# A change to a kernel

A Trainium2 kernel in Tile. Each change is traced through the code before it is run; then its result is given, and at the end why.

## The inputs

From the reference program:

~~~python
D_MODEL = 1024
BATCH = 1
SEQ = 256
DEPTH = 1
CHUNK = 64
HG_HEADS = 8
HG_DK = 64
HG_DV = 64
HG_WIDTH = HG_HEADS * HG_DK
CONV_WIDTH = 512
CONV_K = 3
N_BRANCH = 2
PEER_HEADS = 8
PEER_NKEYS = 128
PEER_N = PEER_NKEYS * PEER_NKEYS
PEER_QDIM = 256
PEER_HALF = PEER_QDIM // 2
PEER_TOPK = 16
PEER_BLOCK = 128
EPS = 1e-6
IN_SPLITS = [HG_WIDTH] * 4 + [CONV_WIDTH] * 3 + [N_BRANCH * D_MODEL]
IN_COLS = sum(IN_SPLITS)
DEPTH_2 = 2
HEAD_DIM = 64
SB_HEADS = 8
SB_WIDTH = SB_HEADS * HEAD_DIM
POOL_WINDOWS = (2, 4, 8, 16)
POOL_WIDTH = D_MODEL // 2
POOL_GROUP = POOL_WIDTH // len(POOL_WINDOWS)
EVEN_IN = 3 * SB_WIDTH + POOL_WIDTH
EVEN_MIX = SB_WIDTH + POOL_WIDTH
MOBA_HEADS = D_MODEL // HEAD_DIM
MOBA_WIDTH = MOBA_HEADS * HEAD_DIM
MOBA_BLOCK = 256
MOBA_TOPK = 3
MOBA_QCHUNK = 16
Q_BLOCK = 128
D_FF = 2816
N_EVEN = (DEPTH_2 + 1) // 2
N_ODD = DEPTH_2 // 2
RMS_EPS = 1e-6
_drawn_inputs = setup_inputs
def setup_inputs(seed=0):
    out = dict(first_inputs(seed))
    for name, value in second_inputs(seed + 1).items():
        if name != "x":
            out[name + "_2"] = value
    return out
def setup_inputs(seed=0):
    import zlib
    import numpy as np
    out = dict(_drawn_inputs(seed))
    spreads = {}
    factors = {'hg_lb_logits': 3.942, 'hg_out_norm_g': 3.575, 'norm_ffn_g': 2.842}
    for name, (base, spread) in spreads.items():
        noise = np.random.default_rng([zlib.crc32(name.encode()), seed]).standard_normal(out[name].shape)
        drawn = base * np.exp(spread * noise) if base else spread * noise
        out[name] = __import__('jax').numpy.asarray(drawn.astype(out[name].dtype))
    for name, factor in factors.items():
        out[name] = (out[name] * factor).astype(out[name].dtype)
    return out
~~~

## The kernel

This version passes the check below. Parts that the changes do not touch are left out, as marked.

~~~python
from contextlib import ExitStack
import numpy as np
import concourse.bacc as bacc
import concourse.bass as bass
import concourse.tile as tile
from concourse import mybir
from concourse.bass_utils import run_bass_kernel_spmd
F32 = mybir.dt.float32
F32R = mybir.dt.float32r
I32 = mybir.dt.int32
U32 = mybir.dt.uint32
U8 = mybir.dt.uint8
AF = mybir.ActivationFunctionType
# ... lines 14 to 20 stand in the diff
KD = D // P
EPS = 1e-6
CB = 8
LEVELS = (4, 8, 16, 32)
BASE = 4
# ... lines 26 to 33 stand in the diff
GAINS = ("norm_mix_g", "norm_ffn_g", "norm_ffn1_2_0", "norm_mix_2_0", "norm_ffn2_2_0",
         "norm_ffn1_2_1", "norm_mix_2_1", "norm_ffn2_2_1", "norm_final_2", "norm_final_g")
VCOLS = {n: i * KD for i, n in enumerate(GAINS)}
_c = len(GAINS) * KD
for _n, _w in (("lb", 8), ("hg_g", 4), ("conv", 12), ("pscale", 4)):
# ... lines 39 to 41 left out
class Net:
    def __init__(self, tc, A, out):
        self.tc, self.nc, self.A, self.out = tc, tc.nc, A, out
        self.order = []
        self.raws, self.his, self.los = {}, {}, {}
        self.c = -1
# ... lines 48 to 56 stand in the diff
            return
        self.raws[i] = self.rawp.tile([P, CB * P], F32, name="raw")
        self.nc.sync.dma_start(self.raws[i], self.A["w"][i])
    def split_hi(self, i):
        if i in self.his or i >= NCHUNK:
            return
        self.load_chunk(i)
        self.his[i] = self.hip.tile([P, CB * P], F32R, name="whi")
        self.nc.scalar.copy(self.his[i], self.raws[i])
    def split_lo(self, i):
# ... lines 67 to 73 stand in the diff
            self.pre(c)
        for i in range(c, c + self.NHI):
            self.split_hi(i)
            self.split_lo(i - 1 if c else i)
        for i in range(c + self.NHI, c + self.NLO + self.NRAW):
# ... lines 79 to 86 stand in the diff
            while s[2] > 0:
                cost = next(s[0], "end")
                if cost == "end":
                    self.sides.remove(s)
                    break
# ... lines 92 to 97 left out
    def hook(self, c, fn):
        self.hooks.append((c, fn))
    def side(self, g, n=1):
        self.sides.append([g, n, 0])
    def drain_sides(self):
        for s in self.sides:
            for _ in s[0]:
                pass
        self.sides = []
# ... lines 107 to 120 left out
        mm(out, wh, xh, start=start, stop=False, skip_group_check=True)
        mm(out, wh, xl, start=False, stop=False, skip_group_check=True)
        mm(out, wl, xh, start=False, stop=stop, skip_group_check=True)
    def pair(self, specs, xh=None, xl=None, nk=KD, pool=None):
        xh = self.xh if xh is None else xh
        xl = self.xl if xl is None else xl
        ps = (pool or self.acc).tile([P, 2, T], F32, name="acc" if pool is None else "sm")
# ... lines 128 to 132 left out
    def tokmajor(self, name, m):
        mm = self.nc.tensor.matmul
        pss = [self.acc.tile([P, 512], F32, name="acc") for _ in range(2)]
        for k in range(KD):
            wh, wl = self.blk(name, k, m, 4)
            for t in range(2):
                xh = self.xh[:, k, t * P:(t + 1) * P]
# ... lines 140 to 144 left out
    def units(self, us):
        for mm, ev in us:
# ... lines 147 to 149 left out
            self.waiting.append(lambda ps=ps, ev=ev: ev(ps))
            if self.norm_pending and self.c - self.first_c < 4:
                continue
            if self.norm_pending:
# ... lines 154 to 156 left out
                def step():
# ... lines 158 to 167 left out
        self.waiting = []
# ... lines 169 to 177 left out
    def stat_k(self, k):
# ... lines 179 to 186 left out
        elif k == 0:
            self.ssum = self.sqp.tile([P, T], F32, name="ssum", bufs=1)
            nc.scalar.activation(self.ssum, xk, AF.Square)
        else:
            sq = self.sqp.tile([P, T], F32, name="sq")
            nc.scalar.activation(sq, xk, AF.Square)
            nc.gpsimd.tensor_tensor(self.ssum, self.ssum, sq, op=ALU.add)
    def rsqrt_a(self, v, w, scale, mul=None):
# ... lines 195 to 197 left out
        nc.vector.tensor_scalar(a, v, scale, EPS if mul is None else 0.0, op0=ALU.mult, op1=ALU.add)
# ... lines 199 to 213 left out
        ps = self.sm.tile([P, 512], F32, name="sm")
# ... lines 215 to 239 left out
    def norm_bcast(self):
        nc = self.nc
        ps = self.sm.tile([P, 2, T], F32, name="sm")
# ... lines 243 to 248 left out
        if self.Rc1 is not None:
            r1 = self.sqp.tile([P, T], F32, name="r1", bufs=1)
            nc.vector.tensor_copy(r1, ps[:, 1, :])
            def rescale():
                for k in range(KD):
                    nc.vector.scalar_tensor_tensor(self.x[:, k, :], self.x[:, k, :], self.gmid[:, k:k + 1],
                                                   r1, op0=ALU.mult, op1=ALU.mult)
# ... lines 256 to 258 left out
        self.nc.vector.tensor_tensor(out, ps, self.R2, op=ALU.mult)
    def split(self, hi, lo, src):
        self.nc.scalar.copy(hi, src)
        self.nc.vector.tensor_tensor(lo, src, hi, op=ALU.subtract)
# ... lines 263 to 283 left out
    def finish_last(self, i, alpha):
        nc = self.nc
        V, S = nc.vector, nc.scalar
# ... lines 287 to 297 left out
        self.last = [self.sqp.tile([P, T], F32, name=n, bufs=1) for n in ("r1", "R")]
# ... lines 299 to 304 left out
    def final(self):
        nc = self.nc
        V, S, G, mm = nc.vector, nc.scalar, nc.gpsimd, nc.tensor.matmul
        ps = self.sm.tile([P, 512], F32, name="sm")
# ... lines 309 to 314 left out
        ps = self.sm.tile([P, 2, T], F32, name="sm")
        self.bcast(ps[:, 0, :], r)
        R = self.sqp.tile([P, T], F32, name="R", bufs=1)
        V.tensor_copy(R, ps[:, 0, :])
        for i in range(4):
            s = slice(2 * i, 2 * i + 2)
            if i < 3:
                V.tensor_tensor(self.x[:, s, :], self.x[:, s, :],
                                R[:, None, :].to_broadcast([P, 2, T]), op=ALU.mult)
            else:
                for k in (6, 7):
                    G.tensor_tensor(self.x[:, k, :], self.x[:, k, :], R, op=ALU.mult)
            o = self.out[2 * i * P:(2 * i + 2) * P, :].rearrange("(k p) t -> p k t", p=P)
            (nc.sync if i < 3 else nc.scalar).dma_start(o, self.x[:, s, :])
    def out_tail(self, name, ks, sl, first, alpha, gcol):
        for i in range(KD // 2):
            for j, k in enumerate(ks):
                for m in (2 * i, 2 * i + 1):
                    self.acc_mm(name, k, m, sl(k), first and j == 0, j == len(ks) - 1)
            self.finish(i, alpha, gcol)
    def run(self, first=0, last=99):
        nc, tc = self.nc, self.tc
        pool = tc.tile_pool
        with pool(name="base", bufs=1) as base, pool(name="sqp", bufs=2) as self.sqp, \
                pool(name="small", bufs=2) as self.small, \
# ... lines 340 to 346 stand in the diff
            self.x = base.tile([P, KD, T], F32, name="x")
            self.xh = base.tile([P, KD, T], F32R, name="xh")
            self.xl = base.tile([P, KD, T], F32R, name="xl")
            self.vec = base.tile([P, NV], F32, name="vec")
# ... lines 351 to 357 stand in the diff
            for i in range(self.NRAW):
                if i > 2:
                    self.load_chunk(i)
                    continue
                self.raws[i] = self.rawp.tile([P, CB * P], F32, name="raw")
                for j in range(2):
                    if i < 2:
                        k = slice(4 * i + 2 * j, 4 * i + 2 * j + 2)
# ... lines 366 to 372 stand in the diff
            nc.vector.memset(self.hsel, 0.0)
            nc.vector.memset(self.hsel[0:64, 0:1], 1.0)
            nc.vector.memset(self.hsel[64:128, 1:2], 1.0)
            for i in range(self.NHI):
                if i > 2:
                    self.split_hi(i)
                    continue
                self.his[i] = self.hip.tile([P, CB * P], F32R, name="whi")
                self.los[i] = self.lop.tile([P, CB * P], F32R, name="wlo")
                for j in range(2):
                    if i < 2:
                        for k in (4 * i + 2 * j, 4 * i + 2 * j + 1):
                            self.norm_k(k, self.gain(GAINS[first]))
                    h = slice(j * hw, j * hw + hw)
                    nc.scalar.copy(self.his[i][:, h], self.raws[i][:, h])
                    nc.vector.tensor_tensor(self.los[i][:, h], self.raws[i][:, h], self.his[i][:, h],
                                            op=ALU.subtract)
            self.norm_pending, self.first_c = True, 1
            for c in range(4):
                for k in (2 * c, 2 * c + 1):
                    self.hook(c, lambda k=k: self.stat_k(k))
            lb = self.lower_bound(base)
            self.hook(4, lambda: next(lb, None))
            self.hook(5, lambda: next(lb, None))
            self.gmid = self.gain("norm_final_g")
            self.gnext = base.tile([P, KD], F32, name="gnext")
            nc.gpsimd.tensor_tensor(self.gnext, self.gmid, self.gain("norm_ffn1_2_0"), op=ALU.mult)
            stages = [
                lambda g: self.mixer1(g), lambda g: self.peer(g),
                lambda g: self.ffn("a0", g), lambda g: self.even(g), lambda g: self.ffn("b0", g),
                lambda g: self.ffn("a1", g), lambda g: self.odd(g), lambda g: self.ffn("b1", g)]
            for i, st in enumerate(stages):
                if i > last:
                    break
                if i < first:
# ... lines 408 to 410 left out
            if last < 90:
                for _ in self.norm_steps():
                    pass
                self.drain_sides()
                for k in range(KD):
                    nc.sync.dma_start(self.out[k * P:(k + 1) * P, :], self.x[:, k, :])
                return
# ... lines 418 to 429 stand in the diff
                self.tc.tile_pool(name="ffa" + tag, bufs=8) as ap:
            ah = {}
            def ev(f, ps):
                gu = wp.tile([P, 2, T], F32, name="gu")
# ... lines 434 to 437 left out
                def high():
                    nc.vector.tensor_tensor(s, s, gu[:, 1, :], op=ALU.mult)
                    nc.scalar.copy(hi, s)
                def low():
                    nc.vector.tensor_tensor(lo, s, hi, op=ALU.subtract)
# ... lines 443 to 446 left out
                else:
                    self.hook(self.c + 1, high)
                    self.hook(self.c + 2, low)
            def down(k):
                for m in range(KD):
                    self.acc_mm("down" + tag, k, m, ah[k], k == 0, False)
            tail = 4
            nxt = 0
            for f in range(FF):
# ... lines 456 to 458 left out
                while nxt < min(f - 2, FF - tail - 1) and nxt in ah:
# ... lines 460 to 463 left out
            while nxt < FF - tail:
                down(nxt)
                nxt += 1
            self.out_tail("down" + tag, range(FF - tail, FF), lambda k: ah[k], False, 0.5, gcol)
    def mixer1(self, gcol):
        nc = self.nc
        V, S = nc.vector, nc.scalar
        with self.tc.tile_pool(name="m1", bufs=1) as p1, self.tc.tile_pool(name="m1t", bufs=2) as tp:
            ctx = ExitStack()
            ph = ctx.enter_context(self.tc.tile_pool(name="m1h", bufs=1))
            inner = ExitStack()
            pe = inner.enter_context(self.tc.tile_pool(name="m1e", bufs=2))
            big = lambda n, d=F32, f=4, p=p1: p.tile([P, f, T], d, name=n)
            pr, su, kk, qq = (big(n, p=ph) for n in ("pr", "su", "kk", "qq"))
            v = p1.tile([P, 2, 512], F32, name="v")
            gates = big("gates", F32, 16)
            hg, cbt = big("hg"), big("cb")
            u = p1.tile([P, 4, T + 2], F32, name="u")
# ... lines 482 to 490 stand in the diff
            def ev_f(i, ps):
                s = slice(2 * i, 2 * i + 2)
                self.mulR(pr[:, s, :], ps)
                nc.scalar.activation(pr[:, s, :], pr[:, s, :], AF.Sigmoid)
                yield
                for c in (2 * i, 2 * i + 1):
                    V.tensor_scalar(pr[:, c, :], pr[:, c, :], self.lbt[:, 1, c:c + 1],
                                    self.lbt[:, 0, c:c + 1], op0=ALU.mult, op1=ALU.add)
                yield
                V.tensor_scalar(kk[:, s, :], pr[:, s, :], -1.0, 1.0, op0=ALU.mult, op1=ALU.add)
# ... lines 501 to 506 left out
            def ev_v(ps):
                for t in range(2):
                    nc.scalar.activation(v[:, t, :], ps[t], AF.Copy, scale=self.Rc[:, t:t + 1])
# ... lines 510 to 555 left out
            self.drain_sides()
# ... lines 557 to 576 left out
        nc, V = self.nc, self.nc.vector
# ... lines 578 to 590 left out
    def hgrn(self, ph, qp, E, pr, su, kk, qq, v, masks, oT, hg, late, outs):
        nc = self.nc
        V, S, G, mm = nc.vector, nc.scalar, nc.gpsimd, nc.tensor.matmul
        cols = 4 * T
        flat = lambda t: t.rearrange("p a t -> p (a t)")
# ... lines 596 to 598 left out
        maskf = E[:, 0].rearrange("p a t -> p (a t)")[:, 0:(len(LEVELS) + 1) * P]
# ... lines 600 to 640 left out
        def two_banks(shape):
            return [self.sm.tile(shape, F32, name="sm") for _ in range(2)]
# ... lines 643 to 673 left out
        for li, c in enumerate(levels):
# ... lines 675 to 681 left out
            elif c == 64:
                for t in range(2):
                    ps = two_banks([P, 4, 64])
                    for h in range(8):
                        r = rows_of(qk, h)[:, t * P:(t + 1) * P]
                        mm(ps[h % 2][0:64, h // 2, :], r[:, 0:64], r[:, 64:128], start=True, stop=True,
                           skip_group_check=True)
# ... lines 689 to 692 left out
            else:
                ps = two_banks([P, 4, P])
                for h in range(8):
                    r = rows_of(qk, h)
                    mm(ps[h % 2][:, h // 2, :], r[:, 0:P], r[:, P:T], start=True, stop=True,
                       skip_group_check=True)
# ... lines 699 to 703 left out
            ps = self.sm.tile([P, 512], F32, name="sm")
# ... lines 705 to 713 left out
        ps = self.sm.tile([P, 512], F32, name="sm")
        for t in range(2):
            for i in range(4):
                c = t * 8 + 2 * i
                mm(ps[:, c:c + 2], ssq[:, i, t * P:(t + 1) * P], self.hsel, start=True, stop=True,
                   skip_group_check=True)
# ... lines 720 to 724 left out
        S.copy(rx, r[:, :, None].to_broadcast([P, 16, 64]))
# ... lines 726 to 730 left out
        for h in range(2):
            ps = self.sm.tile([P, 2, T], F32, name="sm")
            for j in range(2):
                for t in range(2):
                    c = t * 8 + 2 * (2 * h + j)
                    mm(ps[:, j, t * P:(t + 1) * P], rx[:, c:c + 2, :].rearrange("p a b -> p (a b)"),
                       self.ident, start=True, stop=True, skip_group_check=True)
            s = slice(2 * h, 2 * h + 2)
            V.tensor_tensor(oT[:, s, :], oT[:, s, :], ps, op=ALU.mult)
            S.copy(yah[:, s, :], oT[:, s, :])
            yield 1.3
            V.tensor_tensor(yal[:, s, :], oT[:, s, :], yah[:, s, :], op=ALU.subtract)
# ... lines 743 to 773 stand in the diff
                def score():
                    p2 = self.sm.tile([P, 2, 2, NKEYS], F32, name="sm")
                    for t in range(2):
# ... lines 777 to 793 stand in the diff
                for k in range(KD):
# ... lines 795 to 826 stand in the diff
                    S.copy(ws[j][0], acts[:, j, :])
            def lo(j):
                if j < NKEYS:
                    V.tensor_tensor(ws[j][1], acts[:, j, :], ws[j][0], op=ALU.subtract)
            def pre(c):
                if c - c0 + 1 not in ws:
# ... lines 833 to 854 stand in the diff
            def tail(i, js):
                for j in js:
                    for m in (2 * i, 2 * i + 1):
                        self.acc_mm("V", j, m, ws[j], j == 0, j == NKEYS - 1)
            n = NKEYS
            for j in range(n - tl):
                for i in range(4):
                    tail(i, [j])
            assert self.ready == n - 1
            self.pre = self.post = None
            self.sqs, gcol = acts[:, 8:24, :].rearrange("p (k c) t -> p k c t", c=2), self.gnext
            tail(0, range(n - 4, n))
            self.finish(0, 1.0, gcol)
            tail(1, range(n - 4, n))
            self.finish(1, 1.0, gcol)
            tail(3, range(n - 4, n - 2))
            tail(2, range(n - 4, n))
# ... lines 872 to 968 stand in the diff
        with self.tc.tile_pool(name="ev", bufs=1) as p1, self.tc.tile_pool(name="evt", bufs=2) as tp:
            big = lambda n, d=F32, f=4: p1.tile([P, f, T], d, name=n)
            v = p1.tile([P, 2, 512], F32, name="v")
            qk = [p1.tile([P, 2, T], F32, name=f"qk{i}") for i in range(4)]
            tri = p1.tile([P, 2, P], F32, name="tri")
            inv = big("inv")
            def consts():
                nc.sync.dma_start(tri, self.A["tri"])
                nc.sync.dma_start(inv, self.A["inv"])
                nc.scalar.preload_act_table_set("natural_log_exp_and_others")
            self.hook(self.c + 4, consts)
            u = p1.tile([P, 4, T + 16], F32, name="u")
            w1, w2 = p1.tile([P, T + 16], F32, name="w1"), p1.tile([P, T + 16], F32, name="w2")
# ... lines 982 to 985 left out
            oh, ol = big("oh", F32R), big("ol", F32R)
            plh, pll = big("plh", F32R), big("pll", F32R)
            mph, mpl = big("mph", F32R), big("mpl", F32R)
            def ev_v(ps):
                for t in range(2):
                    S.activation(v[:, t, :], ps[t], AF.Copy, scale=self.Rc[:, t:t + 1])
# ... lines 992 to 999 left out
            def attn(i):
                zs, ws = [], []
# ... lines 1002 to 1004 left out
                    z = self.sm.tile([P, 512], F32, name="sm")
# ... lines 1006 to 1018 left out
                for j in range(2):
# ... lines 1020 to 1022 left out
                    mm(z[:, T:T + P], tri[:, 0, :], w[:, T:T + P], start=False, stop=True,
                       skip_group_check=True)
# ... lines 1025 to 1028 left out
                o = self.sm.tile([P, 512], F32, name="sm")
# ... lines 1030 to 1040 left out
            def pooling(i):
                for g in (2 * i, 2 * i + 1):
                    src, bufs = u[:, g, :], [w1, w2]
                    for s in range(g + 1):
# ... lines 1045 to 1047 left out
                        src = d
# ... lines 1049 to 1082 left out
            self.drain_sides()
            self.out_tail("ew_out", range(4), sl, False, 1.0, gcol)
    def odd(self, gcol):
        nc = self.nc
        V, S, G, mm = nc.vector, nc.scalar, nc.gpsimd, nc.tensor.matmul
        with self.tc.tile_pool(name="od", bufs=1) as p1, self.tc.tile_pool(name="odt", bufs=2) as tp:
# ... lines 1089 to 1091 left out
            oh, ol = (p1.tile([P, 8, T], F32R, name=n) for n in ("oh", "ol"))
            def consts():
                nc.sync.dma_start(dist, self.A["dist"])
                nc.scalar.preload_act_table_set("natural_log_exp_and_others")
            self.hook(self.c + 4, consts)
            def ev_v(i):
                def f(ps):
                    for t in range(2):
                        S.activation(v[i][:, t, :], ps[t], AF.Copy, scale=self.Rc[:, t:t + 1])
# ... lines 1101 to 1104 left out
            def attn(i):
                ws, sts = [], []
# ... lines 1107 to 1110 left out
                    z = self.sm.tile([P, 512], F32, name="sm")
# ... lines 1112 to 1123 left out
                for w, st in zip(ws, sts):
                    for t, s in sl2:
                        S.activation(w[:, s], w[:, s], AF.Exp, bias=st[:, 2 + t:3 + t], scale=0.125,
                                     accum_out=st[:, 4 + t:5 + t])
# ... lines 1128 to 1135 left out
                    z = self.sm.tile([P, 512], F32, name="sm")
# ... lines 1137 to 1141 left out
                o = self.sm.tile([P, 512], F32, name="sm")
                for j in range(2):
                    h = 2 * i + j
                    w, vv, vs = ws[j], v[h // 8], slice((h % 8) * 64, (h % 8) * 64 + 64)
# ... lines 1146 to 1157 left out
            self.drain_sides()
# ... lines 1159 to 1176 left out
def weights_of(i, order):
    src = sources({n: np.asarray(a) for n, a in i.items()})
    w = np.zeros((NCHUNK, P, CB, P), np.float32)
    for n, (name, k, m) in enumerate(order):
        w[n // CB, :, n % CB, :] = src[name](k, m)
    return w.reshape(NCHUNK, P, CB * P)
def arrays_of(i):
    i = {n: np.asarray(a) for n, a in i.items()}
    A = {"x": np.ascontiguousarray(i["x"][0].T.reshape(KD, P, T).transpose(1, 0, 2))}
    cols = lambda v: np.ascontiguousarray(v.reshape(-1, P).T)
    g = {"norm_mix_g": i["norm_mix_g"][0], "norm_ffn_g": i["norm_ffn_g"][0], "norm_final_g": i["norm_final_g"], "norm_final_2": i["norm_final_2"]}
    for n in ("norm_ffn1_2", "norm_mix_2", "norm_ffn2_2"):
        for l in range(2):
            g[f"{n}_{l}"] = i[n][l]
    vec = np.concatenate([cols(g[n]) for n in GAINS]
                         + [cols(i["hg_lb_logits"][0]), cols(i["hg_lb_logits"][1]), cols(i["hg_out_norm_g"][0])]
                         + [cols(i["conv_w"][0][k]) for k in range(3)]
                         + [cols(i["even_pool_scale_2"][0])], axis=1)
    A["vec"] = np.ascontiguousarray(vec)
    keys = np.stack([i["peer_keys1"][0], i["peer_keys2"][0]], axis=1)
    A["keys"] = np.ascontiguousarray(keys.transpose(3, 0, 1, 2))
    p, c = np.arange(P)[:, None], np.arange(P)[None, :]
# ... lines 1199 to 1206 stand in the diff
    t = np.concatenate([np.broadcast_to(p, (P, P)), np.broadcast_to(p + P, (P, T))], axis=1)
    s = np.concatenate([np.broadcast_to(c, (P, P)), np.broadcast_to(np.arange(T), (P, T))], axis=1)
    A["dist"] = np.where(s <= t, t - s, 1e30).astype(np.float32)
# ... lines 1210 to 1222 stand in the diff
    arrays["w"] = weights_of(inputs, net.order)
    r = run_bass_kernel_spmd(nc, [{"in_" + n: a for n, a in arrays.items()}], core_ids=[0])
    return np.ascontiguousarray(r.results[0]["out_0_dram"].T)[None]
~~~

## The check

Each version is built for the chip and then run in the instruction-level simulator with its race detector on. The run must end, and the outputs must be finite and agree with the reference within bounds. A version can fail by a data race, a semaphore race, a deadlock, NaN or inf, wrong values, a read of memory that it has not written, or a refusal by the build. The simulator fills memory that was never written with NaN and refuses most reads of bytes that still belong to an earlier tile. Tile gives a tile its slot at its first write; tiles of one tag take their slots in the order in which the code first writes them, while other ready work may be reordered; a deadlock over slots is found when the kernel is built.

## Change 1, to the kernel above

~~~diff
--- before.py
+++ after.py
@@ -14,7 +14,6 @@
 ALU = mybir.AluOpType
 AX = mybir.AxisListType
 PSUM = bass.MemoryType.PSUM
-DRAM = bass.MemoryType.DRAM
 P = 128
 D = 1024
 T = 256
@@ -26,8 +25,8 @@
 NKEYS = 128
 PH = 8
 TOPK = 16
-NZ = 32
-TK = 1.2
+GROUP = 4
+STAGES = 3
 FF = 22
 NBLOCKS = 5220
 NCHUNK = -(-NBLOCKS // CB)
@@ -48,9 +47,9 @@
         self.hooks = []
         self.sides = []
         self.norm_pending, self.norm_wait, self.waiting, self.first_c = False, False, [], None
-        self.nz = 0
         self.sqs = None
         self.pre = self.post = None
+        self.share = False
     NRAW, NHI, NLO = 5, 4, 3
     def load_chunk(self, i):
         if i in self.raws or i >= NCHUNK:
@@ -67,7 +66,8 @@
         if i in self.los or i >= NCHUNK:
             return
         self.los[i] = self.lop.tile([P, CB * P], F32R, name="wlo")
-        self.nc.vector.tensor_tensor(self.los[i], self.raws[i], self.his[i], op=ALU.subtract)
+        e = self.nc.gpsimd if self.share and i % 2 else self.nc.vector
+        e.tensor_tensor(self.los[i], self.raws[i], self.his[i], op=ALU.subtract)
     def boundary(self, c):
         self.c = c
         if self.pre:
@@ -79,8 +79,6 @@
             self.load_chunk(i)
         if self.post:
             self.post(c)
-        if self.nz < NZ and c >= 4:
-            self.zero_fill()
         self.run_hooks(c)
         for s in list(self.sides):
             s[2] += s[1]
@@ -340,7 +338,6 @@
                 pool(name="rawp", bufs=self.NRAW) as self.rawp, \
                 pool(name="hip", bufs=self.NHI) as self.hip, \
                 pool(name="lop", bufs=self.NLO) as self.lop, \
-                pool(name="dram", bufs=1, space=DRAM) as dram, \
                 pool(name="accp", bufs=4, space=PSUM) as self.acc, \
                 pool(name="smp", bufs=4, space=PSUM) as self.sm:
             A = self.A
@@ -351,7 +348,6 @@
             self.ident = base.tile([P, P], F32, name="ident")
             self.ones = base.tile([P, 1], F32, name="ones")
             self.mhalf = base.tile([P, 16], F32, name="mhalf")
-            self.G = dram.tile([NKEYS * NKEYS * T, 1], F32, name="G")
             nc.scalar.dma_start(self.vec, A["vec"])
             nc.scalar.preload_act_table_set("natural_log_exp_and_others")
             hw = CB * P // 2
@@ -366,7 +362,7 @@
                         nc.sync.dma_start(self.x[:, k, :], A["x"][:, k, :])
                     h = slice(j * hw, j * hw + hw)
                     nc.sync.dma_start(self.raws[i][:, h], A["w"][i][:, h])
-            nc.gpsimd.dma_start(self.ident, A["ident"])
+            nc.scalar.dma_start(self.ident, A["ident"])
             nc.vector.memset(self.ones, 1.0)
             nc.vector.memset(self.mhalf, -0.5)
             self.hsel = base.tile([P, 2], F32, name="hsel")
@@ -418,12 +414,6 @@
             self.final()
     def gain(self, name):
         return self.vec[:, VCOLS[name]:VCOLS[name] + KD]
-    def zero_fill(self):
-        n = NKEYS * NKEYS * T // NZ
-        g = self.G.rearrange("(a p r c) o -> a p r (c o)", a=NZ, p=P, c=256)
-        r = n // (P * 256)
-        self.nc.sync.dma_start(g[self.nz], self.zero[:, None, :].to_broadcast([P, r, 256]))
-        self.nz += 1
     def ffn(self, tag, gcol):
         nc = self.nc
         with self.tc.tile_pool(name="ffn" + tag, bufs=3) as wp, \
@@ -482,9 +472,7 @@
             masks = p1.tile([P, len(LEVELS) + 1, P], U8, name="masks")
             E = pe.tile([P, len(LEVELS) + 4, 4, T], F32, name="E", bufs=1)
             maskf = E[:, 0].rearrange("p a t -> p (a t)")[:, 0:(len(LEVELS) + 1) * P]
-            nc.gpsimd.dma_start(maskf.rearrange("p (l s) -> p l s", s=P), self.A["masks"])
-            self.zero = p1.tile([P, 256], F32, name="zero")
-            nc.gpsimd.memset(self.zero, 0.0)
+            nc.sync.dma_start(maskf.rearrange("p (l s) -> p l s", s=P), self.A["masks"])
             nc.gpsimd.memset(u[:, :, 0:2], 0.0)
             def vt(n):
                 return tp.tile([P, 2, T], F32, name=n)
@@ -743,31 +731,34 @@
     def peer(self, gcol):
         nc = self.nc
         V, S, mm = nc.vector, nc.scalar, nc.tensor.matmul
-        with self.tc.tile_pool(name="pe", bufs=1) as p1:
-            acts = p1.tile([P, NKEYS, T], F32, name="acts")
-            tail = acts.rearrange("p j t -> p (j t)")
-            self.top = NKEYS * T
-            def carve(n, dt=F32):
-                self.top -= n
-                a = tail[:, self.top:self.top + n]
-                return a if dt == F32 else a.bitcast(dt)
-            sc = carve(PH * 4 * NKEYS).rearrange("p (h t s n) -> p h t s n", h=PH, t=2, s=2)
-            topk = self.topk(carve, sc)
-            next(topk)
-            live = self.top // T
-            keys = carve(PH * 2 * NKEYS).rearrange("p (h s n) -> p h s n", h=PH, s=2)
+        with self.tc.tile_pool(name="pe", bufs=1) as p1, self.tc.tile_pool(name="peh", bufs=2) as hp:
+            acts = self.acts = p1.tile([P, NKEYS, T], F32, name="acts")
+            self.iota = p1.tile([P, NKEYS], F32, name="iota")
+            self.hot, self.p1 = hp, p1
+            flat = acts.rearrange("p j t -> p (j t)")
+            top = [NKEYS]
+            def rows(n):
+                top[0] -= n
+                return top[0]
+            r = {n: rows(k) for n, k in (("sc", 16), ("val", 2), ("idx", 2), ("idf", 2), ("ab", 2), ("sel", 2),
+                                         ("ts", 1), ("pos", 1), ("gate", 1), ("s2", 1), ("bit", 4), ("cand", 8),
+                                         ("cand2", 1))}
+            live = top[0]
+            kr, qr, xr = rows(8), rows(6), rows(8)
+            keys = flat[:, kr * T:(kr + 8) * T].rearrange("p (h s n) -> p h s n", h=PH, s=2)
             self.hook(self.c + 3, lambda: nc.sync.dma_start(keys, self.A["keys"]))
-            qv = [carve(2 * T).rearrange("p (s t) -> p s t", s=2) for _ in range(3)]
-            xn = carve(KD * T).rearrange("p (k t) -> p k t", k=KD)
+            self.hook(self.c + 4, lambda: nc.sync.dma_start(self.iota, self.A["iota"]))
+            qv = [acts[:, qr + 2 * i:qr + 2 * i + 2, :] for i in range(3)]
+            xn = acts[:, xr:xr + 8, :]
             def normed():
                 for k in range(KD):
                     g = VCOLS["norm_ffn_g"] + k
                     V.scalar_tensor_tensor(xn[:, k, :], self.x[:, k, :], self.vec[:, g:g + 1], self.R,
                                            op0=ALU.mult, op1=ALU.mult)
-                    yield 0.33
-            assert self.nz == NZ
-            while self.nz < NZ:
-                self.zero_fill()
+                    yield 0.5
+            self.share = True
+            self.scored = 0
+            self.passed, self.done = 0, 0
             def ev(h, ps):
                 q = qv[h % 3]
                 self.mulR(q, ps)
@@ -777,17 +768,28 @@
                         for s in range(2):
                             mm(p2[:, t, s, :], q[:, s, t * P:(t + 1) * P], keys[:, h, s, :], start=True,
                                stop=True, skip_group_check=True)
-                    S.copy(sc[:, h], p2)
+                    d = acts[:, r["sc"] + 2 * h:r["sc"] + 2 * h + 2, :]
+                    S.copy(d.rearrange("p s (t n) -> p t s n", t=2), p2)
+                    self.scored = h + 1
                 self.hook(self.c + 2, score)
                 if h == 0:
-                    self.side(normed(), 0.6)
-                    self.hook(self.c + 2, lambda: self.side(topk, TK))
+                    self.side(normed(), 0.8)
+                    self.hook(self.c + 2, lambda: self.side(self.select(r), 2.0))
             us = self.pairs([(("wq", 2 * h), ("wq", 2 * h + 1)) for h in range(PH)], ev)
             self.units(us[:-1])
             ps = us[-1][0]()
             for k in range(KD):
                 self.split(self.xh[:, k, :], self.xl[:, k, :], xn[:, k, :])
             us[-1][1](ps)
+            def gelu(j, ps):
+                d, n = acts[:, j - 1:j + 1, :], GROUP * self.passed
+                if n < T:
+                    S.activation(d[:, :, n:], ps[:, :, n:], AF.Gelu)
+                if n:
+                    t = hp.tile([P, 2, T], F32, name="ge", bufs=1)
+                    S.activation(t[:, :, :n], ps[:, :, :n], AF.Gelu)
+                    V.tensor_tensor(d[:, :, :n], d[:, :, :n], t[:, :, :n], op=ALU.mult)
+                self.done = j + 1
             for j in range(NKEYS):
                 if j % 2 == 0:
                     ps = self.acc.tile([P, 2, T], F32, name="acc")
@@ -795,32 +797,13 @@
                     self.mm3(ps[:, j % 2, :], "U", k, j, self.xh[:, k, :], self.xl[:, k, :],
                              k == 0 and j % 2 == 0, k == KD - 1)
                 if j == live:
-                    self.drain_sides()
-                if j % 2 == 1:
-                    def gelu(j=j, ps=ps):
-                        S.activation(acts[:, j - 1:j + 1, :], ps, AF.Gelu)
-                    if j < NKEYS - 1:
-                        gelu()
-            gv = self.G.rearrange("(j p t) o -> p j (t o)", p=P, t=T)
-            gt, ws, tl = {}, {}, 4
-            def gload(q):
-                if q >= NKEYS // 4:
-                    return
-                src = gv[:, 4 * q:4 * q + 4, :]
-                if q == 0:
-                    bufs = [self.sqp.tile([P, T], F32, name=n, bufs=b)
-                            for n, b in (("sq", 2), ("sq", 2), ("ssum", 1), ("r1", 1))]
-                    for i in range(4):
-                        nc.gpsimd.dma_start(bufs[i], src[:, i, :])
-                        gt[i] = bufs[i]
-                    return
-                buf = self.xh[:, 4:8, :].bitcast(F32) if q == 1 else acts[:, 4 * q - 8:4 * q - 4, :]
-                nc.gpsimd.dma_start(buf, src)
-                for i in range(4):
-                    gt[4 * q + i] = buf[:, i, :]
-            def weigh(j):
-                if j < NKEYS:
-                    V.tensor_tensor(acts[:, j, :], acts[:, j, :], gt[j], op=ALU.mult)
+                    assert self.passed, "the rows of the selection are still in use"
+                if j % 2 == 1 and j < NKEYS - 1:
+                    gelu(j, ps)
+            self.drain_sides()
+            assert self.passed == T // GROUP
+            self.share = False
+            ws, tl = {}, 4
             def hi(j):
                 if j < NKEYS:
                     ws[j] = (self.xh[:, j % 8, :], self.xl[:, j % 8, :])
@@ -833,22 +816,15 @@
                     hi(c - c0 + 1)
             def post(c):
                 j = c - c0
-                if j % 4 == 3:
-                    gload(j // 4 + 2)
                 while self.ready < min(j + 1 + max(0, j - 119), NKEYS - 1):
                     self.ready += 1
                     if self.ready not in ws:
                         hi(self.ready)
                     lo(self.ready)
-                    weigh(self.ready + 1)
             self.ready = 0
-            gload(0)
-            weigh(0)
-            weigh(1)
             hi(0)
             lo(0)
-            gelu()
-            gload(1)
+            gelu(NKEYS - 1, ps)
             c0 = len(self.order) // CB
             self.pre, self.post = pre, post
             self.open_acc()
@@ -872,97 +848,142 @@
             self.finish(2, 1.0, gcol)
             tail(3, range(n - 2, n))
             self.finish(3, 1.0, gcol)
-    def topk(self, carve, sc):
-        nc, tc = self.nc, self.tc
+    def select(self, r):
+        nc = self.nc
         V, S = nc.vector, nc.scalar
-        iot = carve(16)
-        tok = carve(2)
-        def consts():
-            nc.sync.dma_start(iot, self.A["iota"])
-            nc.sync.dma_start(tok, self.A["tok"])
-        self.hook(self.c + 4, consts)
-        adr = carve(PH * 2 * TOPK, I32).rearrange("p (h t k) -> p h t k", h=PH, t=2)
-        gat = carve(PH * 2 * TOPK).rearrange("p (h t k) -> p h t k", h=PH, t=2)
-        NB = 2
-        val = [carve(64).rearrange("p (t s k) -> p t s k", t=2, s=2) for _ in range(NB)]
-        idx = [carve(64, U32).rearrange("p (t s k) -> p t s k", t=2, s=2) for _ in range(NB)]
-        idf = [carve(64).rearrange("p (t s k) -> p t s k", t=2, s=2) for _ in range(NB)]
-        s2 = carve(4 * NKEYS).rearrange("p (t s n) -> p t s n", t=2, s=2)
-        cand = [carve(512).rearrange("p (t n) -> p t n", t=2) for _ in range(NB)]
-        cand2 = carve(512).rearrange("p (t n) -> p t n", t=2)
-        ts = [carve(32).rearrange("p (t k) -> p t k", t=2) for _ in range(NB)]
-        pos = [carve(32, U32).rearrange("p (t k) -> p t k", t=2) for _ in range(NB)]
-        ab = carve(64, U32).rearrange("p (t s k) -> p t s k", t=2, s=2)
-        abf = carve(64).rearrange("p (t s k) -> p t s k", t=2, s=2)
-        oh = carve(1024).rearrange("p (x k n) -> p x k n", x=4, k=TOPK)
-        sel = carve(64).rearrange("p (t s k) -> p t s k", t=2, s=2)
-        sm_ = carve(8)
-        af = carve(32).rearrange("p (t k) -> p t k", t=2)
-        yield 0
-        for h in range(PH):
-            b = h % NB
-            for t in range(2):
+        acts, iota = self.acts, self.iota
+        H16 = PH * TOPK
+        for t in range(2):
+            half = slice(t * P, t * P + P)
+            def row(n, i=0, dt=F32):
+                a = acts[:, r[n] + i, half]
+                return a if dt == F32 else a.bitcast(dt)
+            def heads(a):
+                return a.rearrange("p (h k) -> p h k", h=PH)
+            s2, c2 = row("s2"), row("cand2")
+            val, idx = [row("val", s) for s in range(2)], [row("idx", s, U32) for s in range(2)]
+            ts, pos = row("ts"), row("pos", 0, U32)
+            for h in range(PH):
+                while h >= self.scored:
+                    yield 100.0
                 for s in range(2):
-                    src, tmp = sc[:, h, t, s, :], s2[:, t, s, :]
-                    vv, ii = val[b][:, t, s, :], idx[b][:, t, s, :]
+                    src = row("sc", 2 * h + s)
+                    vv, ii = val[s][:, h * 16:h * 16 + 16], idx[s][:, h * 16:h * 16 + 16]
                     V.max(vv[:, 0:8], src)
                     V.max_index(ii[:, 0:8], vv[:, 0:8], src)
-                    yield 0.42
-                    V.match_replace(out=tmp, in_to_replace=vv[:, 0:8], in_values=src, imm_value=-3e38)
-                    V.max(vv[:, 8:16], tmp)
-                    V.max_index(ii[:, 8:16], vv[:, 8:16], tmp)
-                    yield 0.63
-            V.tensor_copy(idf[b], idx[b])
-            for t in range(2):
-                c3 = cand[b][:, t, :].rearrange("p (a c) -> p a c", a=TOPK)
-                V.tensor_tensor(c3, val[b][:, t, 0, :, None].to_broadcast([P, TOPK, TOPK]),
-                                val[b][:, t, 1, None, :].to_broadcast([P, TOPK, TOPK]), op=ALU.add)
-                vv, ii = ts[b][:, t, :], pos[b][:, t, :]
-                V.max(vv[:, 0:8], cand[b][:, t, :])
-                yield 1.0
-                V.max_index(ii[:, 0:8], vv[:, 0:8], cand[b][:, t, :])
-                V.match_replace(out=cand2[:, t, :], in_to_replace=vv[:, 0:8], in_values=cand[b][:, t, :],
-                                imm_value=-3e38)
-                yield 0.67
-                V.max(vv[:, 8:16], cand2[:, t, :])
-                V.max_index(ii[:, 8:16], vv[:, 8:16], cand2[:, t, :])
-                yield 0.7
-            V.tensor_scalar(ab[:, :, 0, :], pos[b], 4, None, op0=ALU.logical_shift_right)
-            V.tensor_scalar(ab[:, :, 1, :], pos[b], 15, None, op0=ALU.bitwise_and)
-            V.tensor_copy(abf, ab)
-            ohx = oh
-            V.tensor_tensor(ohx, abf.rearrange("p t s k -> p (t s) k")[:, :, :, None]
-                            .to_broadcast([P, 4, TOPK, TOPK]),
-                            iot[:, None, None, :].to_broadcast([P, 4, TOPK, TOPK]), op=ALU.is_equal)
-            yield 1.5
-            V.tensor_tensor(ohx, ohx, idf[b].rearrange("p t s k -> p (t s) k")[:, :, None, :]
-                            .to_broadcast([P, 4, TOPK, TOPK]), op=ALU.mult)
-            yield 1.13
-            V.reduce_sum(sel.rearrange("p t s k -> p (t s) k"), ohx, axis=AX.X)
-            yield 1.13
-            V.tensor_scalar(af, sel[:, :, 0, :], float(NKEYS), None, op0=ALU.mult)
-            V.tensor_tensor(af, af, sel[:, :, 1, :], op=ALU.add)
-            for t in range(2):
-                V.tensor_scalar(adr[:, h, t, :], af[:, t, :], float(T), tok[:, t:t + 1], op0=ALU.mult,
-                                op1=ALU.add)
-                V.tensor_scalar(sm_[:, t:t + 1], ts[b][:, t, 0:1], -1.0, None, op0=ALU.mult)
-                S.activation(gat[:, h, t, :], ts[b][:, t, :], AF.Exp, bias=sm_[:, t:t + 1],
-                             accum_out=sm_[:, 2 + t:3 + t])
+                    yield 0.68
+                    V.match_replace(out=s2, in_to_replace=vv[:, 0:8], in_values=src, imm_value=-3e38)
+                    V.max(vv[:, 8:16], s2)
+                    V.max_index(ii[:, 8:16], vv[:, 8:16], s2)
+                    yield 1.02
+            a4, b4 = heads(val[0]), heads(val[1])
+            cr = acts[:, r["cand"]:r["cand"] + PH, half]
+            for k in range(5):
+                na, nb = (1 << k, 16 >> k) if k < 4 else (1, 1)
+                a0 = (1 << k) - 1
+                V.tensor_tensor(cr[:, :, 16 * k:16 * k + na * nb].rearrange("p h (a b) -> p h a b", a=na),
+                                a4[:, :, a0:a0 + na, None].to_broadcast([P, PH, na, nb]),
+                                b4[:, :, None, 0:nb].to_broadcast([P, PH, na, nb]), op=ALU.add)
+                if k % 2:
+                    yield 0.6
+            for h in range(PH):
+                c = cr[:, h, 0:65]
+                vv, ii = ts[:, h * 16:h * 16 + 16], pos[:, h * 16:h * 16 + 16]
+                V.max(vv[:, 0:8], c)
+                V.max_index(ii[:, 0:8], vv[:, 0:8], c)
+                V.match_replace(out=c2[:, 0:65], in_to_replace=vv[:, 0:8], in_values=c, imm_value=-3e38)
+                yield 0.83
+                V.max(vv[:, 8:16], c2[:, 0:65])
+                V.max_index(ii[:, 8:16], vv[:, 8:16], c2[:, 0:65])
+                yield 0.53
+            bk, bq, br, bs = (row("bit", i, U32) for i in range(4))
+            f = [row("bit", i) for i in range(4)]
+            ab = [row("ab", s) for s in range(2)]
+            V.tensor_scalar(bk, pos, 4, None, op0=ALU.logical_shift_right)
+            V.tensor_scalar(bq, pos, 15, None, op0=ALU.bitwise_and)
+            V.tensor_scalar(br, bk, -1.0, 4.0, op0=ALU.mult, op1=ALU.add)
+            V.tensor_tensor(bs, bq, br, op=ALU.logical_shift_right)
+            yield 0.9
+            V.tensor_copy(ab[0], bs)
+            V.tensor_tensor(bs, bs, br, op=ALU.logical_shift_left)
+            V.tensor_tensor(ab[1], bq, bs, op=ALU.subtract)
+            yield 0.8
+            V.memset(bs, 1)
+            V.tensor_tensor(br, bs, bk, op=ALU.logical_shift_left)
+            V.tensor_copy(f[1], br)
+            V.scalar_tensor_tensor(ab[0], f[1], -1.0, ab[0], op0=ALU.add, op1=ALU.add)
+            yield 0.9
+            idf = [row("idf", s) for s in range(2)]
+            for s in range(2):
+                V.tensor_copy(idf[s], idx[s])
+            gate, g3 = row("gate"), heads(row("gate"))
+            V.tensor_tensor(g3, heads(ts), heads(ts)[:, :, 0:1].to_broadcast([P, PH, TOPK]), op=ALU.subtract)
+            S.activation(gate, gate, AF.Exp)
+            yield 0.8
+            sel = [row("sel", s) for s in range(2)]
+            oh = acts[:, r["sc"]:r["sc"] + 16, half].rearrange("p r (k a) -> p r k a", a=TOPK)
+            for s in range(2):
+                V.tensor_tensor(oh, ab[s].rearrange("p (r k) -> p r k", k=8)[:, :, :, None]
+                                .to_broadcast([P, 16, 8, TOPK]),
+                                iota[:, None, None, 0:TOPK].to_broadcast([P, 16, 8, TOPK]), op=ALU.is_equal)
+                yield 2.3
+                for i in range(2):
+                    o = oh[:, i::2]
+                    V.tensor_tensor(o, o, heads(idf[s])[:, :, None, :].to_broadcast([P, PH, 8, TOPK]),
+                                    op=ALU.mult)
+                    yield 1.2
+                V.reduce_sum(sel[s].rearrange("p (r k) -> p r k", k=8), oh, axis=AX.X)
+                yield 2.3
+            z = row("s2")
+            V.reduce_sum(z[:, 0:PH], g3, axis=AX.X)
+            V.reciprocal(z[:, PH:2 * PH], z[:, 0:PH])
+            V.tensor_tensor(g3, g3, z[:, PH:2 * PH, None].to_broadcast([P, PH, TOPK]), op=ALU.mult)
+            ps = self.sm.tile([P, 4, P], F32, name="sm")
+            for i, a in enumerate((gate, sel[0], sel[1])):
+                nc.tensor.transpose(ps[:, i, :], a, self.ident)
+            tr = self.hot.tile([P, 3, P], F32, name="tr")
+            S.copy(tr, ps[:, 0:3, :])
+            yield 0.7
+            self.side(self.gating(t, tr), 0.5 if t == 0 else 0.75)
+            for x in self.sides:
+                if x[0].__name__ == "select":
+                    x[1] = 1.0
+    def gating(self, t, tr):
+        nc = self.nc
+        V, S = nc.vector, nc.scalar
+        acts, G = self.acts, GROUP
+        n = P // G
+        first, second, prod = {}, {}, {}
+        def hots(g):
+            a, b = (self.hot.tile([P, G, NKEYS], F32, name=x) for x in ("ha", "hb"))
+            for o, i in ((b, 1), (a, 2)):
+                V.tensor_tensor(o, tr[:, i, g * G:g * G + G, None].to_broadcast([P, G, NKEYS]),
+                                self.iota[:, None, :].to_broadcast([P, G, NKEYS]), op=ALU.is_equal)
+            first[g], second[g] = b, a
+        def scale(g):
+            for q in range(G):
+                i = g * G + q
+                S.activation(first[g][:, q, :], first[g][:, q, :], AF.Copy, scale=tr[:, 0, i:i + 1])
+        def product(g):
+            prod[g] = ps = self.sm.tile([P, G, NKEYS], F32, name="sm")
+            a, b = second.pop(g), first.pop(g)
+            for q in range(G):
+                nc.tensor.matmul(ps[:, q, :], a[:, q, :], b[:, q, :], start=True, stop=True,
+                                 skip_group_check=True)
+        def use(g):
+            ps, J = prod.pop(g), self.done
+            s = slice(t * P + g * G, t * P + g * G + G)
+            o = ps.rearrange("p q j -> p j q")
+            if J:
+                V.tensor_tensor(acts[:, 0:J, s], acts[:, 0:J, s], o[:, 0:J, :], op=ALU.mult)
+            if J < NKEYS:
+                S.copy(acts[:, J:, s], o[:, J:, :])
+            self.passed += 1
+        for step in range(n + STAGES):
+            for d, f in ((3, use), (2, product), (1, scale), (0, hots)):
+                if 0 <= step - d < n:
+                    f(step - d)
             yield 1.0
-            V.reciprocal(sm_[:, 4:6], sm_[:, 2:4])
-            for t in range(2):
-                V.tensor_scalar(gat[:, h, t, :], gat[:, h, t, :], sm_[:, 4 + t:5 + t], None, op0=ALU.mult)
-            cur = []
-            for t in range(2):
-                for k in range(TOPK):
-                    d = nc.gpsimd.indirect_dma_start(
-                        out=self.G, out_offset=bass.IndirectOffsetOnAxis(ap=adr[:, h, t, k:k + 1], axis=0),
-                        in_=gat[:, h, t, k:k + 1], in_offset=None, compute_op=ALU.add)
-                    for e in cur:
-                        tc.declare_no_dep(d.ins, e.ins, reason="distinct experts of one head, or tokens")
-                    cur.append(d)
-                    if k % 8 == 7:
-                        yield 0.15
     def even(self, gcol):
         nc = self.nc
         V, S, G, mm = nc.vector, nc.scalar, nc.gpsimd, nc.tensor.matmul
@@ -1199,8 +1220,7 @@
     A["ident"] = np.eye(P, dtype=np.float32)
     A["masks"] = np.stack([((p // (2 * l) == c // (2 * l)) & (p % (2 * l) < l) & (c % (2 * l) >= l))
                            for l in LEVELS] + [(p // BASE == c // BASE) & (p <= c)], axis=1).astype(np.float32)
-    A["iota"] = np.broadcast_to(np.arange(16, dtype=np.float32), (P, 16)).copy()
-    A["tok"] = (np.arange(P)[:, None] + np.array([[0, P]])).astype(np.float32)
+    A["iota"] = np.broadcast_to(np.arange(NKEYS, dtype=np.float32), (P, NKEYS)).copy()
     A["tri"] = np.ascontiguousarray(np.stack([-(p >= c).astype(np.float32), -np.ones((P, P), np.float32)], axis=1))
     cnt = np.stack([1.0 / np.minimum(np.arange(T) + 1, w) for w in (2, 4, 8, 16)]).astype(np.float32)
     A["inv"] = np.ascontiguousarray(np.broadcast_to(cnt, (P, 4, T)))
@@ -1210,13 +1230,13 @@
     return A
 def kernel(**inputs):
     arrays = arrays_of(inputs)
-    nc = bacc.Bacc("TRN2", target_bir_lowering=False, num_devices=1)
+    nc = bacc.Bacc("TRN2", target_bir_lowering=False, num_devices=1, dynamic_dma_scratch_size=1024)
     A = {n: nc.dram_tensor("in_" + n, a.shape, mybir.dt.from_np(a.dtype), kind="ExternalInput").ap()
          for n, a in arrays.items()}
     A["w"] = nc.dram_tensor("in_w", (NCHUNK, P, CB * P), F32, kind="ExternalInput").ap()
     out = nc.dram_tensor("out_0_dram", (D, T), F32, kind="ExternalOutput").ap()
     E = mybir.EngineType
-    with tile.TileContext(nc) as tc, tc.manual_schedule(engines={E.PE, E.DVE, E.Activation, E.SP}):
+    with tile.TileContext(nc) as tc, tc.manual_schedule(engines={E.PE, E.DVE, E.Activation, E.SP, E.Pool}):
         net = Net(tc, A, out)
         net.run()
     assert len(net.order) == NBLOCKS
~~~

### Trace

1. Hunks in order.
- `DRAM`, `NZ`, `TK`, `self.nz` go; `GROUP = 4`, `STAGES = 3`, `self.share` come.
- `split_lo`: odd chunks go to GpSimd while `share` holds; it writes an F32R `wlo` tile.
- `zero_fill`, the `dram` pool, `G`, `zero` are removed.
- The `ident` and `masks` DMAs move to the scalar and sync queues.
- `peer`: scratch is whole rows of `acts`; new `iota` [128,128], pool `peh` (tags `tr`, `ha`, `hb`, `ge`); `gelu` splits on `self.passed`; `gload` and `weigh` go.
- `select` replaces `topk`: 65 candidates per head, bit decoding, PE transposes into an `sm` tile.
- `gating`: one-hot matmuls into `sm` tiles, written into `acts` columns.
- Host: `iota` widened, `tok` gone, DMA scratch 1024, Pool added to `manual_schedule`.

2. Row map. `rows` counts down from 128: sc 112-127, val 110, idx 108, idf 106, ab 104, sel 102, ts 101, pos 100, gate 99, s2 98, bit 94-97, cand 86-93, cand2 85, so `live` = 85. Then keys 77-84, qv 71-76, xn 63-70. `row` takes only the columns `half`, so scratch of half t lies in that half's token columns.

3. Does `use` overwrite live scratch? `S.copy(acts[:, J:, s], ...)` covers rows J to 127 for four columns. For t=0 the columns lie in 0-127; `select` has issued its last half-0 read (the transposes) before `self.side(self.gating(t, tr), ...)`, and then works on columns 128-255. Rows 63-84 (xn, qv, keys) span both halves. The last `score` precedes gating, since `while h >= self.scored` holds `select` until head 7 is scored. xn is read by `self.split` before the U loop. Between `score(7)` and `use` lie more than 30 units of yield cost at 2.0 per chunk, so the split is issued first.

4. Does `gelu` overwrite scratch? Rows below 63 are free. With n = 4·`passed`, columns n: are overwritten; columns :n are multiplied in place. From j = 85 upward, columns n: include half-1 scratch, so `select` must be done with each of its t=1 rows before `gelu` reaches that row; having finished t=1 by j = 85 is enough. The assert at `j == live` tests only `passed` > 0. The count: per half, 16·1.7 = 27.2, plus 1.2, 8·1.36 = 10.9, 0.9+0.8+0.9+0.8 = 3.4, 2·7.0 = 14, 0.7, in all 57.4. Half 0 takes about 29 chunks at rate 2.0. Half 1 runs at `x[1] = 1.0` and takes about 57 chunks. One U row j uses 8 blocks, one chunk with CB = 8. The wq phase is 16 chunks; `select` starts about 7 chunks in, so about 9 chunks run before j = 0. Half 0 ends near j = 17 to 22, half 1 near j = 75 to 80. This is before row 85. The debt handling of `yield 100.0` is partly in left-out lines 92-97.

5. The `yield 100.0`. `s[2] += s[1]` adds 2.0 per chunk, and each cost is presumably subtracted in the left-out lines. Does `select` ever meet the wait? `hook(c+2, score)` is queued before the hook that starts `select`, so `scored` is at least 1 at the start. A head costs 3.4 units, 1.7 chunks; a head is scored every 2 chunks. `select` gains 0.3 chunk per head, so it can reach h = `scored`. Head 0 scored at chunk C. Budget after boundary C+m is 2(m+1). The test for head h comes after 3.4h is spent and the generator resumes, needing budget above 3.4h. For h=1: budget 4 at m=1 exceeds 3.4, while `scored` would become 2 at m=2 if the heads were scored every 2 chunks from the start. At m=0 costs 0.68, 1.02, 0.68 run, balance -0.38. At m=1 balance 1.62: 1.02 runs, 0.6 remains, the next step tests h=1 against `scored`. How `ev` times are spaced (waiting for the norm may batch the first heads) is left out. A full 100 debt would cost 50 chunks, delaying half 0 to near j = 70, and half 1 past row 85 while the assert still holds. Whether the debt is capped is not printed; no finding rests on it.

6. Order within `passed`. n = 4·`passed` assumes passed groups are columns 0..n. gating(0) takes 35 steps at 0.5, 70 chunks; gating(1) starts about 57 chunks later, at 0.75. gating(0)'s last `use` comes at about 70 chunks after its start. gating(1)'s first `use` is step 3, about 4 chunks after its start, so at about 61. Both generators then run together: at that point gating(0) has done about 31 steps, 28 uses, columns 0-111. gating(1)'s `use(0)` covers columns 128-131 yet raises `passed` to 29, so `gelu` takes n = 116.

7. Follow that `gelu(j)`, j near 80. Columns 112-115 have not been passed, yet `V.tensor_tensor(d[:, :, :n], d[:, :, :n], t...)` multiplies the old contents of rows j-1, j there: keys or qv data, finite. Columns 128-131 hold gates, but `S.activation(d[:, :, n:], ...)` overwrites them with plain Gelu, and no later `use` gates them. Both give finite wrong activations. Is the overlap real? Check the start offset: after `self.side(gating(0))` the rate of `select` is 1.0, and 57.4 units less the final 0.7 give 57 chunks. gating(0), yield 1.0 at 0.5 per chunk, steps every second chunk: step k at chunk 2k, last step 34 at 68. gating(1): steps at 57, 58, 59or 60, 61; first `use` near 61. Seven chunks overlap.

8. A second effect of the overlap: tags `ha`, `hb` have 2 slots. In one generator, step s runs `product(s-2)`, then `hots(s)`; group s-1 and s hold both slots, s-2 having been freed by its product. With two generators, gating(0) at chunk 57 is at step 28 and holds groups 27, 28, both still awaiting `product`. gating(1)'s `hots(0)` asks for a third `hb` slot. It waits for `product(27)`, issued at gating(0) step 29, later in code. `product(27)` on PE needs `scale(27)`, already issued, so it can run. But gating(1) `hots(1)` may come next, needing `product(28)`, which follows in PE order the U matmuls of later chunks. Those need `wlo` from `split_lo` on DVE for even chunks. DVE order is fixed by `manual_schedule` and its queue is FIFO. `los` runs 2 chunks ahead, and `product(28)` comes at chunk 60, past `hots(1)` at 58; `gelu` multiplies on DVE also free the single `ge` slot. gating(0) `hots(29)` at 58 then needs a further release, and by chunk 59 four groups are outstanding against 2 slots: a `hots` waits for a `product` whose `scale` depends on in-order later work. The cycle closes: `hots` on DVE, `product` on PE, `scale` on ScalarE behind the copy of a `use`, which waits for that `use`'s DVE multiply behind `hots`.

9. Remaining places. The 65 candidates cover a=0 (b<16), a 1-2 (b<8), 3-6 (b<4), 7-14 (b<2), 15 (b=0), enough for (a+1)(b+1) ≤ 16. Decoding pos 64: bk 4, br 0, a = 16-1 = 15, b = 0. `oh[:, i::2]` pairs row 2h+i with head h. The product gives [idx2, idx1], matching partition and row j. GpSimd `split_lo` touches SBUF only.

10. Forecast. Steps 6-8 depend on budget pacing partly left out. If the two `gating` generators overlap as counted, the slot cycle of step 8 is found at build, ahead of the wrong values of step 7. A deadlock is the expected first failure; a pass needs pacing that separates the generators.

Verdict before the run: it deadlocks (chance of passing: 27 in 100).

### Result

The version deadlocked.

~~~text
DeadlockException: Deadlock detected!
Tile hb_6497 (needed by I-6498, InstTensorTensor from kernel.py::960) is waiting for a slot of tag 'hb' (without tag= or offset=, a tile's tag is its name) of pool 'peh' (bufs=2); all of that tag's slots are held by hb_6402, hb_6447.
Tile raw_6593 (needed by I-6594, InstDMACopy from kernel.py::58) is waiting for a slot of tag 'raw' (without tag= or offset=, a tile's tag is its name) of pool 'rawp' (bufs=5); all of that tag's slots are held by raw_6340, raw_6388, raw_6433, raw_6483, raw_6543.
If the tiles on a line above must be live at the same time, raise bufs= for their tag or give some of them another tag.
  line 1239, in kernel: with tile.TileContext(nc) as tc, tc.manual_schedule(engines={E.PE, E.DVE, E.Activation, E.SP, E.Pool}):
~~~

## Trying a fix

Step 8 found this slot cycle. The `hots` at line 960 needs `hb_6497` while `hb_6402` and `hb_6447` fill the 2 slots of `peh`; DVE stalls there, so `raw_6593` finds all 5 `raw` slots held. Deferring `gating(1)` until `passed` shows half 0 finished cures step 7's column error too.

~~~diff
--- before.py
+++ after.py
@@ -980,4 +980,6 @@
                 S.copy(acts[:, J:, s], o[:, J:, :])
             self.passed += 1
+        while self.passed < t * n:
+            yield 1.0
         for step in range(n + STAGES):
             for d, f in ((3, use), (2, product), (1, scale), (0, hots)):
~~~

With one generator at a time, `hots(s)` needs only `product(s-2)`, which stands earlier in the code, so every slot wait points backwards. `passed` counts columns in order, and `gelu` sees the right `n`. The later start pushes part of `gating(1)` into `drain_sides`. Remaining risks: whether `select` leaves its half-1 rows before row 85, and a race or value error that the deadlock hid. Chance of passing: 77 in 100.

The patched version passed the check.

The run confirms that the slot cycle is gone; the patched version was not run on a chip. The patch cures the fault. It gives up filling the `gating` pipeline with half 1 while half 0's last products are used, and by the trace's counts pushes part of half 1 into `drain_sides`. Those counts, and the later start they give, rest on the budget lines that are left out. No run tested the column order alone; the code, where the loop holds `gating(1)` until `passed` is 32, supports it.

## Why change 1 failed

The rule comes from the code. A step issues `product(s-2)` before `hots(s)`, so one generator keeps both `hb` slots between steps, and each allocation follows the `product` that frees its slot. A second generator breaks that order, which `manual_schedule` keeps on DVE and PE. Before the change no such tiles existed: `topk` was started once and worked in carved parts of `acts`.

On a chip. The build stops while the instructions are being ordered, so no program exists and nothing reaches a chip.

The trace in hindsight. Step 8 decided it: one generator fills both `hb` slots, and a second asks for a third. The message does not say which generator wrote `hb_6402`, `hb_6447` or `hb_6497`. Step 7's "Seven chunks overlap" is false as the span of the two generators: by its own counts, 57 to 68 is eleven chunks; seven (61 to 68) covers only first `use` to last step. Step 7 is also wrong to take off the final 0.7: `yield 0.7` stands before `self.side(self.gating(t, tr), ...)`, so the whole 57.4 lies between the two starts. Step 8's closing chain is a guess that the message does not name; its second line points to `raw`. Steps 4 to 7 rested on the left-out budget lines; the result bears out that the generators overlap. The `passed` fault of steps 6-7 showed in no run; the patched version does not have it.

To carry over. When a generator that keeps tiles of one tag live across its yields is started more than once as a side task under `manual_schedule`, compare its length in chunks with the gap between starts. If instances overlap, add up their live tiles against `bufs` and check that each freeing instruction is written before the next allocation, or can still run while the engine that waits for the slot stands still.
